# A change to a kernel

A Trainium2 kernel in raw Bass. Each change is traced through the code before it is run; then its result is given, and at the end why.

## The inputs

From the reference program:

~~~python
D_MODEL = 1024
BATCH = 1
SEQ = 256
DEPTH = 4
HEAD_DIM = 64
ROT_DIM = HEAD_DIM // 4
ROPE_THETA = 500000.0
N_MIXERS = 3
A_HEADS = D_MODEL // HEAD_DIM
A_KV_HEADS = 4
A_WINDOW = 128
WIN_BLK = 128
B_HEADS = D_MODEL // HEAD_DIM
B_GROUPS = ((128, 1), (512, 4), (2048, 16))
C_HEADS = D_MODEL // HEAD_DIM
MOBA_BLOCK = 256
MOBA_TOPK = 3
MOBA_QCHUNK = 16
D_FF = ((8 * D_MODEL + 3 * 256 - 1) // (3 * 256)) * 256
DN_ALPHA = (2 * DEPTH) ** 0.25
DN_BETA = (8 * DEPTH) ** -0.25
LN_EPS = 1e-5
NEG = -1e30
DEPTH_2 = 2
MEM_TOKENS = 256
N_BRANCH = 4
BRANCH_DIM = 512
CONV_DIM = 512
CONV_WIDTH = 3
DSA_HEADS = 8
DSA_HEAD_DIM = 64
IDX_HEADS = 8
IDX_DIM = 64
TOPK_MAX = 256
Q_BLOCK = 128
HG_HEADS = 4
HG_DK = 128
HG_DV = 128
HG_CHUNK = 64
MEM_HEADS = 4
MEM_HEAD_DIM = 128
ROT_DIM_2 = DSA_HEAD_DIM // 4
FFN_DIM = ((8 * D_MODEL // 3 + 255) // 256) * 256
EPS = 1e-6
IN_COLS = sum(SPLIT_SIZES)
_drawn_inputs = setup_inputs
def setup_inputs(seed=0):
    out = dict(first_inputs(seed))
    for name, value in second_inputs(seed + 1).items():
        if name != "x":
            out[name + "_2"] = value
    return out
def setup_inputs(seed=0):
    import zlib
    import numpy as np
    out = dict(_drawn_inputs(seed))
    spreads = {}
    factors = {'a_b_qkv': 2.876,
     'a_sinks': 5.562,
     'dsa_q_norm_2': 8.0,
     'dsa_k_norm_2': 8.0,
     'hgrn_lower_bounds_2': 4.111,
     'hgrn_out_norm_2': 5.581,
     'mem_norm_2': 8.0,
     'mem_q_norm_2': 8.0,
     'mem_k_norm_2': 8.0,
     'norm_ffn_2': 2.752}
    for name, (base, spread) in spreads.items():
        noise = np.random.default_rng([zlib.crc32(name.encode()), seed]).standard_normal(out[name].shape)
        drawn = base * np.exp(spread * noise) if base else spread * noise
        out[name] = __import__('jax').numpy.asarray(drawn.astype(out[name].dtype))
    for name, factor in factors.items():
        out[name] = (out[name] * factor).astype(out[name].dtype)
    return out
~~~

## The kernel

This version passes the check below. Parts that the changes do not touch are left out, as marked.

~~~python
from contextlib import ExitStack
import concourse.bass as bass
from concourse import mybir
import numpy as np
F32 = mybir.dt.float32
F32R = mybir.dt.float32r
I32 = mybir.dt.int32
ALU = mybir.AluOpType
ACT = mybir.ActivationFunctionType
AX = mybir.AxisListType
P = 128
SEQ, D = 256, 1024
T = SEQ // P
KC = D // P
NW = 512
# ... lines 16 to 18 left out
SLOTS = 3
HD, ROT = 64, 16
HALF = ROT // 2
THETA = 500000.0
DEPTH, DEPTH2 = 4, 2
ALPHA = (2 * DEPTH) ** 0.25
NEG = -1e30
TAKEN = -3e38
# ... lines 27 to 38 left out
PI_IN = 3.1415925
N_FIRST, N_LATE = 3, DEPTH2 * 9
SMALL = 64 + 64 + 64 + 8
class Steps:
    def __init__(self, eng, sem):
        self.eng, self.sem, self.n = eng, sem, 0
    def did(self, ins):
        ins.then_inc(self.sem, 1)
        self.n += 1
    def settle(self, but=0):
        self.eng.wait_ge(self.sem, self.n - but)
def build(nc, x_in, positions, ln_g, ln_b, a_w_qkv, a_b_qkv, a_sinks, a_w_o, a_b_o, b_w_qkv, b_w_o, c_w_qkv, c_w_o,
# ... lines 51 to 53 left out
    with ctx:
        def sb(name, shape, dt=F32):
            return ctx.enter_context(nc.sbuf_tensor(name, shape, dt))
        def sem(name):
            return ctx.enter_context(nc.semaphore(name))
# ... lines 59 to 74 left out
        sm = sb("sm", [P, 3, 768])
        pts = sb("pts", [P, 2, 768])
# ... lines 77 to 93 left out
        sk8 = sb("sk8", [P, 2, 16])
# ... lines 95 to 103 left out
        abo = arena[:, 5120:6144]
# ... lines 105 to 120 left out
        HSTATE = [blk(0)[:, 0:512], blk(0)[:, 512:1024], blk(2)[:, 0:512]]
# ... lines 122 to 127 left out
        banks = {n: ctx.enter_context(nc.psum_tensor(f"bank_{n}", [P, 512], F32))
                 for n in ("L0", "L1", "S0", "S1", "T0", "T1", "O0", "O1")}
        LB, SB, TB, OB = (["L0", "L1"], ["S0", "S1"], ["T0", "T1"], ["O0", "O1"])
        QB = SB + LB
        ACC = [["S0", "S1"], ["O0", "O1"]]
        raw_full = [[sem(f"raw_full{q}_{h}") for h in range(2)] for q in range(SLOTS)]
        hi_done, lo_done = sem("hi_done"), sem("lo_done")
        lin_done = sem("lin_done")
        aev, dev = sem("act_evacuated"), sem("dve_evacuated")
        draw_full = [sem("draw_full0"), sem("draw_full1")]
        dhi_done, dlo_done = sem("dhi_done"), sem("dlo_done")
        down_done = sem("down_done")
        sum_done = sem("sum_done")
        silu_done, h_done = sem("silu_done"), sem("hidden_done")
        tp_done = sem("transposed")
        thi_done, tlo_done = sem("thi_done"), sem("tlo_done")
        turn_done = sem("turn_done")
        rope_done = sem("rope_done")
# ... lines 146 to 152 stand in the diff
        in_full, out_full = sem("in_full"), sem("out_full")
        loaded, late_loaded = sem("loaded"), sem("late_loaded")
        gb_full, rows_full = sem("gb_full"), sem("rows_full")
        const_done = sem("const_done")
        trig = sem("trig")
        rel_done, rel_used = sem("rel_done"), sem("rel_used")
        sel_done = sem("sel_done")
        conv_done = sem("conv_done")
        hg_act, hg_dve, hg_pe = sem("hg_act"), sem("hg_dve"), sem("hg_pe")
        dve_step, act_step, pool_step = sem("dve_step"), sem("act_step"), sem("pool_step")
        stages = []
# ... lines 164 to 170 stand in the diff
            return st
        def load_gains(rows, after):
            add("gains", rows=rows, after=after)
            n["gb"] += len(rows)
        def split(src, ready, dst, nkc=KC, inside=False):
            st = add("split", src=src, ready=ready, dst=dst, nkc=nkc)
            st["deferred"] = inside
            n["tp"] += nkc // 2
            n["sg"] += nkc // 2
            return (tlo_done, [[st["at"]["sg"] + k // 2 + 1 for k in range(nkc)]] * T, dst)
        second, last_ffn = [None], [None]
        def finishes(w, t, last):
            n["lin"] += 1
# ... lines 184 to 190 stand in the diff
            second[0] = None
            if lhs:
                for half in range(2):
                    chunks.append(([(0, cols(weights, half * NW, (half + 1) * NW))], KC, NW))
                for t in range(T):
                    for half in range(2):
                        finishes(n["w"] + half, t, t == T - 1)
                n["w"] += 2
            else:
                last_ffn[0]["then"] = st
            n["dev"] += 2 * T
            n["stat"] += T
            n["xr"] += T
            n["tp"] += 2 * T
            n["sg"] += 2 * T
            second[0] = st
            return (tlo_done, [[st["at"]["sg"] + 2 * t + k // 4 + 1 for k in range(KC)] for t in range(T)], (xt_hi, xt_lo))
        def linear(lhs, loads, ncols, evac, nkc=KC, turned=False, func=ACT.Copy, narrow=None, after=(),
                   into=LB, mid=None, inside=None, **kw):
# ... lines 210 to 220 left out
        def pair(lhs, loads, evac, kws):
            st = add("pair", lhs=lhs, second=second[0], evac=evac, w=n["w"],
                     two=[dict(evac=evac, w=n["w"] + q, ncols=NW, turned=False, narrow=None, func=ACT.Copy, **kw)
# ... lines 224 to 239 left out
        def turn(src, ready, dst, nb_=4):
# ... lines 241 to 245 left out
            add("rope", buf=buf, nh=nh, table=table, after=after)
            n["rope"] += 1
            return (rope_done, n["rope"])
        def headnorm(buf, nh, hd, gain, after, gate=None):
            add("headnorm", buf=buf, nh=nh, hd=hd, gain=gain, after=after, gate=gate)
# ... lines 251 to 257 stand in the diff
                st["deferred"] = True
# ... lines 259 to 265 stand in the diff
                for row, (pieces, _, _) in enumerate(u["rows"]):
                    for mask, products in pieces:
                        width = sum(c for _, _, c in products)
                        if used + width > NW:
                            bank, used = bank + 1, 0
                        u["pieces"].append((row, off, width, bank, used, mask, products))
                        off, used = off + width, used + width
                u["cols"], u["banks"] = off, bank + 1
                per_bank = 3 * P if off > NW else NW
                u["turns"] = [(c, min(c + per_bank, off)) for c in range(0, off, per_bank)]
                bank0 += u["banks"]
                n["seg"] += u["banks"]
# ... lines 278 to 284 stand in the diff
            st = add("ffn", lhs=lhs, second=second[0], w=n["w"], d=n["d"], wu=w_up, wd=w_dn, alpha=alpha,
                     evacuate=evacuate, index=n["ffn"], mem=mem, then=None, mem_split=None)
            second[0], last_ffn[0] = None, st
            n["ffn"] += 1
            for j in range(FJ):
# ... lines 290 to 327 left out
        lhs = split(x, x_is, (xt_hi, xt_lo))
        for i in range(DEPTH):
            kind, j = i % 3, i // 3
            if kind == 0:
# ... lines 332 to 343 left out
                is_in = pair(lhs, [a_cols(2), a_cols(0)], "bias",
                             [dict(tk=tks[0], c=2, v=vv, inn=n["inn"]), dict(tk=tks[1], c=0, v=vv, inn=n["inn"])])
                if i == 0:
                    add("masks")
                k_ok = rope(heads(tks[0]), 8, 0, is_in[0])
                pair_end()
# ... lines 350 to 355 stand in the diff
                turn(tks[1], q_ok, qT[:, 0:4])
                first = (turn_done, n["turn"])
                behind = [turn(tk, ok, qT[:, 4:8])]
                units = []
                for h in range(16):
                    kv, rows = h // 4, []
                    for t in range(T):
                        m, nk = causal(1, t)
# ... lines 364 to 368 left out
                o_is = attention(units, HD ** -0.5, [(turn_done, n["turn"]), (dev, n["dev"])], first, behind, in_twos=True)
                wo, bias = a_w_o[j], True
            elif kind == 1:
# ... lines 372 to 374 left out
                def b_cols(which, g, half):
                    c0 = (g * 3 + which) * D + half * NW
                    return [(0, cols(b_w_qkv[j], c0, c0 + NW))]
                for half in range(2):
# ... lines 379 to 388 left out
                    for which, g in todo:
# ... lines 390 to 393 left out
                        st = linear(lhs, b_cols(which, g, half), NW, "act", dst=dst, after=after)
                        done = (aev, n["aev"])
                        if which < 2:
                            ok = rope(dst.rearrange("p t (h d) -> p t h d", d=HD), 8, 0, done)
                        for f in pend:
# ... lines 399 to 407 stand in the diff
                                [(masks[:, 2:4, :], prod[0:2]), (masks[:, 4, :], prod[2:3])]
# ... lines 409 to 415 stand in the diff
                kT = blk(2, 2048).rearrange("p (h s) -> p h s", s=SEQ)
                vv = blk(4, 2048).rearrange("p (t c) -> p t c", t=T)
                def c_cols(c):
                    return [(0, cols(c_w_qkv[j], c * NW, (c + 1) * NW))]
# ... lines 420 to 426 left out
                for c in range(2, 6):
                    which, half = c // 2, c % 2
# ... lines 429 to 438 left out
                units = []
                for h in range(16):
                    rows = []
                    for t in range(T):
                        m, nk = causal(0, t)
                        rows.append(([(m, [(head_ap(qT, h, t * P, t * P + P), head_ap(kT, h, 0, nk), nk)])],
                                     [vv[:, s, h * HD:h * HD + HD] for s in range(nk // P)],
                                     r[:, t, h * HD:h * HD + HD]))
                    units.append(dict(rows=rows, dv=HD, sink=None))
                o_is = attention(units, HD ** -0.5, [(aev, n["aev"])], (turn_done, n["turn"]), [st], in_twos=True)
                wo, bias = c_w_o[j], False
            load_gains([ln_g[i, 0], ln_b[i, 0]], [o_is, (x_ready, n["xr"])])
# ... lines 451 to 457 stand in the diff
                ffn(lhs, w_gate_up[i], w_down[i], ALPHA)
                lhs = renorm("layer", r, ALPHA)
                x_is = (x_ready, n["xr"])
            else:
                m = mem_rows(0, [x_is])
                m_is = (x_ready, n["xr"])
# ... lines 464 to 468 left out
        for l in range(DEPTH2):
# ... lines 470 to 480 left out
            sel = smflat[:, 1536:2048].rearrange("p (t c) -> p t c", t=T)
# ... lines 482 to 528 left out
            units = []
# ... lines 530 to 534 left out
            o_is = attention(units, 128 ** -0.5, [], (turn_done, n["turn"]), [], fill=[st], ps=ps2, rounds=6)
# ... lines 536 to 547 left out
            fill = [linear(lhs, w_cols(c0), NW, "act", turned=True, dst=blk(b_).rearrange("p (h s) -> p h s", s=SEQ), after=[])
# ... lines 549 to 623 left out
        full, count = [], [0] * SLOTS
        for w, (loads, _, _) in enumerate(chunks):
# ... lines 626 to 785 left out
        def _(act):
# ... lines 787 to 803 left out
            def rows_hi(st, t):
                for g in range(2):
                    q = st["at"]["tp"] + 2 * t + g
                    act.wait_ge(tp_done, q + 1)
                    act.activation(xt_hi[:, 4 * g:4 * g + 4, t * P:(t + 1) * P],
                                   banks[TB[q % 2]][:, :].rearrange("p (k s) -> p k s", s=P), ACT.Copy).then_inc(thi_done, 1)
            def group_hi(st, g):
                hi, q = st["dst"][0], st["at"]["tp"] + g
                act.wait_ge(tp_done, q + 1)
                act.activation(hi[:, 2 * g:2 * g + 2, :], banks[TB[q % 2]][:, :].rearrange("p (k s) -> p k s", s=SEQ),
                               ACT.Copy).then_inc(thi_done, 1)
            def evacuated(st, t, bank):
                act.wait_ge(lin_done, lin_at[st["w"], t])
                ps = banks[bank]
                if st["turned"]:
                    act.activation(st["dst"][:, 2 * t:2 * t + 2, :], ps[:, :].rearrange("p (h s) -> p h s", s=SEQ),
                                   st["func"]).then_inc(aev, 1)
                elif st["narrow"]:
# ... lines 822 to 825 left out
                    act.activation(iwb[:, t, :], ps[:, 192:200], ACT.Copy, scale=8 ** -0.5).then_inc(aev, 1)
                else:
                    act.activation(st["dst"][:, t, :], ps[:, 0:st["ncols"]], st["func"]).then_inc(aev, 1)
# ... lines 829 to 832 left out
            for st in stages:
# ... lines 834 to 842 left out
                elif st["kind"] == "bound_logs":
# ... lines 844 to 848 left out
                    act.activation(lbp[:, 5, :], lbp[:, 4, :], ACT.Ln, bias=1.0).then_inc(trig, 1)
# ... lines 850 to 890 left out
                elif st["kind"] == "turn":
                    for t in range(T):
                        act.wait_ge(tp_done, at["tp"] + t + 1)
                        act.activation(st["dst"][:, 0:st["nb"], t * P:t * P + P],
                                       banks[TB[(at["tp"] + t) % 2]][:, 0:st["nb"] * P].rearrange("p (h s) -> p h s", s=P),
                                       ACT.Copy).then_inc(turn_done, 1)
                elif st["kind"] == "attention":
                    U = st["units"]
                    def exps(i):
                        u, k = U[i], at["unit"] + i
                        act.wait_ge(nb_done, k + 1)
                        if u["sink"]:
                            j, h = u["sink"]
                            step.did(act.activation(es[:, k % 4, 0:len(u["rows"])], nb[:, k % 4, 0:len(u["rows"])], ACT.Exp,
                                                    bias=sinks[:, j, h:h + 1]))
                        for row in range(len(u["rows"])):
                            mine = [q for q in u["pieces"] if q[0] == row]
                            q = slice(mine[0][1], mine[-1][1] + mine[-1][2])
# ... lines 909 to 914 stand in the diff
                        act.wait_ge(pv_done, k + 1)
                        for row, (_, _, o) in enumerate(u["rows"]):
                            ins = act.activation(o, banks[OB[k % 2]][:, row * u["dv"]:(row + 1) * u["dv"]], ACT.Copy,
                                                 scale=rl[:, k % 4, row:row + 1])
                        ins.then_inc(o_done, 1)
                    steps = len(U) + 3
                    for late in st["fill"]:
                        after(late)
# ... lines 923 to 928 stand in the diff
                            split_hi(*split_at(st["fill"], i, steps))
                        for late, t in ends(st["fill"], i - 1, steps):
                            evacuated(late, t, LB[t])
                    for late, t in ends(st["fill"], steps - 1, steps):
                        evacuated(late, t, LB[t])
                elif st["kind"] == "ffn":
                    w0, d0 = st["w"], st["d"]
                    then, mem_split = st["then"], st["mem_split"]
                    def hi_down(j):
# ... lines 938 to 941 left out
                        for k in range(2):
                            act.activation(dhi[d % 2, k][:, :], draw[:, d % 2, k, :], ACT.Copy).then_inc(dhi_done, 1)
# ... lines 944 to 947 left out
                    def hidden_hi(j, t=None):
                        q = at["tp"] + j + (t == 1)
                        ts = slice(0, SEQ) if t is None else slice(t * P, (t + 1) * P)
                        act.wait_ge(tp_done, q + 1)
# ... lines 952 to 985 left out
                elif st["kind"] == "select":
# ... lines 987 to 989 left out
                    for e in range(4 * T):
                        t, k = e // 4, at["rel"] + e
                        nk = P * (t + 1)
                        act.wait_ge(s_done, at["seg"] + e + 1)
                        if k >= 2:
                            act.wait_ge(rel_used, k - 1)
                        act.activation(relu2[:, k % 2, :, 0:nk],
                                       banks[SB[(at["seg"] + e) % 2]][:, :].rearrange("p (h s) -> p h s", s=SEQ)[:, :, 0:nk],
                                       ACT.Relu, scale=HD ** -0.5).then_inc(rel_done, 1)
# ... lines 999 to 1001 left out
                elif st["kind"] == "decay_logs":
                    ha, hd_, hp = st["counts"]
                    act.wait_ge(aev, st["aev_z"])
# ... lines 1005 to 1008 left out
                    act.activation(blk(2), blk(2), ACT.Ln, bias=1.0).then_inc(hg_act, 1)
                elif st["kind"] == "decay_sums":
                    ha, hd_, hp = st["counts"]
                    if st["l"] > 0:
# ... lines 1013 to 1017 left out
                        act.activation(blk(7), blk(7), ACT.Ln, bias=1.0).then_inc(hg_act, 1)
# ... lines 1019 to 1029 left out
                elif st["kind"] == "hgrn":
                    ha, hd_, hp = st["counts"]
                    late = st["fill"]
                    for t in range(T):
                        act.wait_ge(tp_done, at["tp"] + t + 1)
# ... lines 1035 to 1040 left out
                    for t in range(T):
                        act.wait_ge(hg_pe, hp + T + 3 + t + 1)
                        act.activation(hyc[:, t, :], banks[OB[t]][:, :], ACT.Copy).then_inc(hg_act, 1)
        @block.vector
        def _(dve):
            step = Steps(dve, dve_step)
            splitting = [0]
            def split_lo(w, halves=(0, 1)):
                if w >= WIDE:
                    return
                _, nkc, ncols = chunks[w]
# ... lines 1052 to 1067 left out
            def group_lo(st, g):
                hi, lo = st["dst"]
                dve.wait_ge(thi_done, st["at"]["sg"] + g + 1)
                dve.tensor_tensor(lo[:, 2 * g:2 * g + 2, :],
                                  banks[TB[(st["at"]["tp"] + g) % 2]][:, :].rearrange("p (k s) -> p k s", s=SEQ),
                                  hi[:, 2 * g:2 * g + 2, :].bitcast(F32), ALU.subtract).then_inc(tlo_done, 1)
            def add_residual(st, t, h):
                dst, cs = st["dst"], slice(h * NW, (h + 1) * NW)
                if st["lhs"]:
                    dve.wait_ge(lin_done, lin_at[st["w"] + h, t])
# ... lines 1078 to 1089 stand in the diff
                    dve.wait_ge(dev, st["at"]["dev"] + 2 * t + h + 1)
                    step.did(dve.bn_stats(bns[:, t, h, :], st["dst"][:, t, h * NW:(h + 1) * NW]))
            def statistics(st, t):
                if st["norm"] == "layer":
                    step.settle()
# ... lines 1095 to 1097 left out
                    dve.tensor_tensor_reduce(out=smflat[:, 0:D], in0=st["dst"][:, t, :], in1=st["dst"][:, t, :], scale=1.0,
                                             scalar=0.0, op0=ALU.mult, op1=ALU.add,
                                             accum_out=vst[:, t:t + 1]).then_inc(var_done, 1)
# ... lines 1101 to 1104 left out
                    step.did(dve.scalar_tensor_tensor(out=x[:, t, :], in0=st["dst"][:, t, :], scalar=mv[:, t, 0:1],
                                                      in1=gb[:, 0, :], op0=ALU.subtract, op1=ALU.mult))
# ... lines 1107 to 1115 left out
                    dve.scalar_tensor_tensor(out=r[:, t, :], in0=st["dst"][:, t, :], scalar=rs[:, t:t + 1],
                                             in1=gb[:, 0, :], op0=ALU.mult, op1=ALU.mult).then_inc(x_ready, 1)
# ... lines 1118 to 1130 left out
            def biased(st, t, bank):
                dve.wait_ge(rows_full, 16 * st["inn"])
                dve.wait_ge(lin_done, lin_at[st["w"], t])
                ps, c0 = banks[bank], st["c"] * NW
                if st["c"] < 2:
                    dve.tensor_tensor(st["tk"][:, t, :], ps[:, :], abias[:, c0:c0 + NW], ALU.add).then_inc(dev, 1)
# ... lines 1137 to 1141 left out
                dve.tensor_tensor(st["v"][:, t, :], ps[:, 256:512], abias[:, c0 + 256:c0 + 512], ALU.add).then_inc(dev, 1)
# ... lines 1143 to 1151 left out
            def lifted(w, t, half, bank, held, first=False):
                gate, gate_is = held
                h0 = half * NW
                dve.wait_ge(aev, gate_is)
                dve.wait_ge(lin_done, lin_at[w, t])
                if first:
                    dve.tensor_tensor(r[:, t, h0:h0 + NW], gate[:, t, :], banks[bank][:, :], ALU.mult).then_inc(dev, 1)
# ... lines 1159 to 1162 left out
            for st in stages:
                at = st["at"]
                if st["kind"] == "setup":
# ... lines 1166 to 1199 left out
                    for dst, a in ((rope_s, r_), (rope_c, c_)):
                        ins = dve.tensor_scalar(dst[:, :, :, :].rearrange("p b t c -> p (b t c)"), a, PI_IN, -PI_IN,
# ... lines 1202 to 1204 left out
                    ins.then_inc(trig, 1)
# ... lines 1206 to 1253 left out
                elif st["kind"] == "pair":
                    a, b = st["two"]
                    split_upto(st["w"] + 1)
                    if st["evac"] == "bias":
                        biased(a, 0, LB[0])
                    if st["second"]:
                        rows_lo(st["second"], 1)
                    if st["evac"] == "bias":
                        biased(b, 0, LB[1])
# ... lines 1263 to 1268 stand in the diff
                elif st["kind"] == "renorm":
                    w = st["w"]
                    if st["lhs"]:
                        split_upto(w + 1)
                        if st["second"]:
# ... lines 1274 to 1300 left out
                elif st["kind"] == "rope":
# ... lines 1302 to 1306 left out
                    cs, sn = (f[:, st["table"]].unsqueeze(2).to_broadcast([P, T, nh, HALF]) for f in (rope_c, rope_s))
# ... lines 1308 to 1313 left out
                elif st["kind"] == "dup":
                    dve.wait_ge(rope_done, at["rope"])
                    dve.tensor_copy(st["buf"][:, :, :, HD:2 * HD], st["buf"][:, :, :, 0:HD]).then_inc(rope_done, 1)
                elif st["kind"] == "headnorm":
                    nh, hd = st["nh"], st["hd"]
                    dve.wait_ge(*st["after"])
                    dve.wait_ge(x_ready, at["xr"])
# ... lines 1321 to 1338 left out
                elif st["kind"] == "norms":
                    count = at["stat"]
                    if st["layer"]:
# ... lines 1342 to 1348 left out
                        for t in range(T):
                            dve.wait_ge(var_done, count + t + 1)
# ... lines 1351 to 1353 left out
                        for t in range(T):
                            dve.wait_ge(rstd_done, count + t + 1)
# ... lines 1356 to 1360 left out
                    if at["xr"]:
                        dve.wait_ge(x_ready, at["xr"])
# ... lines 1363 to 1365 left out
                    for t in range(T):
                        dve.wait_ge(rstd_done, count + t + 1)
                        dve.scalar_tensor_tensor(out=r[:, t, :], in0=x[:, t, :], scalar=rs[:, t:t + 1], in1=mix_gain,
                                                 op0=ALU.mult, op1=ALU.mult).then_inc(x_ready, 1)
                elif st["kind"] == "attention":
                    U = st["units"]
                    if at["sel"]:
                        dve.wait_ge(sel_done, at["sel"])
# ... lines 1374 to 1396 stand in the diff
                    def copies(i):
                        u, k = U[i], at["unit"] + i
# ... lines 1399 to 1404 stand in the diff
                    def reciprocal(i):
                        u, k = U[i], at["unit"] + i
                        count = len(u["rows"])
                        dve.wait_ge(p_done, k + 1)
                        if u["sink"]:
                            step.did(dve.tensor_tensor(ls[:, k % 4, 0:count], ls[:, k % 4, 0:count], es[:, k % 4, 0:count],
                                                       ALU.add))
                            step.settle()
                        dve.reciprocal(rl[:, k % 4, 0:count], ls[:, k % 4, 0:count]).then_inc(rl_done, 1)
# ... lines 1414 to 1424 left out
                elif st["kind"] == "ffn":
# ... lines 1426 to 1448 left out
                            dve.scalar_tensor_tensor(out=x[:, t, q], in0=x[:, t, q], scalar=st["alpha"],
                                                     in1=banks[ACC[t][h]][:, :], op0=ALU.mult, op1=ALU.add).then_inc(dev, 1)
# ... lines 1451 to 1465 left out
                    for j in range(2, FJ - 1):
# ... lines 1467 to 1472 left out
                        if st["mem"] and j == 4:
                            dve.wait_ge(rows_full, 16 * st["mem"]["inn"])
# ... lines 1475 to 1630 left out
                        step.did(dve.tensor_scalar(st["sel"][:, t, 0:P * (t + 1)], score[t][:, left, :], TAKEN / 2, NEG,
                                                   ALU.is_gt, ALU.mult))
                    for t in range(T):
                        step.settle(1 - t)
                        dve.tensor_tensor(st["sel"][:, t, 0:P * (t + 1)], st["sel"][:, t, 0:P * (t + 1)], causal(0, t)[0],
                                          ALU.add).then_inc(sel_done, 1)
        @block.tensor
        def _(pe):
            held = {}
            def take(bank):
                if bank in held:
                    pe.wait_ge(*held.pop(bank))
# ... lines 1643 to 1694 left out
            def three(bank, lhs, w, t, ks, first=False, rows=False):
                ready, values, (xh, xl) = lhs
                wh, wl = wide(whi, w, KC, NW), wide(wlo, w, KC, NW)
                for k in ks:
                    if rows and k % 2 == 0:
                        pe.wait_ge(ready, values[t][k + 1])
                    if first and k in (0, KC // 2):
                        pe.wait_ge(lo_done, 2 * w + 1 + (k > 0))
                    for q, (xx, ww) in enumerate(((xh, wh), (xl, wh), (xh, wl))):
                        mm = pe.matmul(banks[bank][:, :], xx[:, k, t * P:(t + 1) * P], ww[:, k, :],
                                       start=(k == 0 and q == 0), stop=(k == KC - 1 and q == 2))
                if ks[-1] == KC - 1:
                    mm.then_inc(lin_done, 1)
            def turn_group(st, g):
                pe.wait_ge(*st["ready"])
                name = TB[(st["at"]["tp"] + g) % 2]
                take(name)
                for k in range(2):
                    for t in range(T):
                        c0, o0 = (2 * g + k) * P, k * SEQ + t * P
                        mm = pe.transpose(banks[name][:, o0:o0 + P], st["src"][:, t, c0:c0 + P], ident[:, :])
                mm.then_inc(tp_done, 1)
                held[name] = (tlo_done, st["at"]["sg"] + g + 1)
            ALL, LATE = list(range(KC)), 6
            for st in stages:
# ... lines 1720 to 1740 left out
                elif st["kind"] == "lifts":
                    w = st["w"]
                    ready, values, (xh, xl) = st["lhs"]
                    for t in range(T):
                        for h in range(2):
# ... lines 1746 to 1748 left out
                            for k in range(4):
                                if t == 0 and k % 2 == 0:
                                    pe.wait_ge(ready, values[0][k + 1])
                                    pe.wait_ge(lo_done, 2 * (w + h) + 1 + k // 2)
                                for q, (xx, ww) in enumerate(((xh, wh), (xl, wh), (xh, wl))):
                                    mm = pe.matmul(banks[name][:, :], xx[:, k, t * P:(t + 1) * P], ww[:, k, :],
                                                   start=(k == 0 and q == 0), stop=(k == 3 and q == 2))
                            mm.then_inc(lin_done, 1)
# ... lines 1757 to 1782 left out
                elif st["kind"] == "attention":
                    U = st["units"]
                    pe.wait_ge(*st["first"])
                    def scores(i):
                        u, was = U[i], -1
                        for q, (row, off, width, bank, b0, m, products) in enumerate(u["pieces"]):
# ... lines 1789 to 1791 left out
                            for qq, kk, nk in products:
                                mm = pe.matmul(banks[name][:, b0:b0 + nk], qq, kk, start=True, stop=True)
                                b0 += nk
                            was = bank
                            if q + 1 == len(u["pieces"]) or u["pieces"][q + 1][3] != bank:
# ... lines 1797 to 1812 stand in the diff
                        for q, (c0, c1) in enumerate(u["turns"]):
                            name = TB[(u["tp0"] + q) % 2]
                            take(name)
# ... lines 1816 to 1827 stand in the diff
                                mm = pe.matmul(banks[name][:, row * u["dv"]:(row + 1) * u["dv"]],
                                               pts[:, k % 2, c * P:(c + 1) * P], v, start=(q == 0), stop=(q == len(vs) - 1))
                                c += 1
                        mm.then_inc(pv_done, 1)
                        held[name] = (o_done, k + 1)
# ... lines 1833 to 1848 left out
                elif st["kind"] == "ffn":
                    w0, d0, sg0, tp0, h0 = st["w"], st["d"], at["sg"], at["tp"], at["h"]
# ... lines 1851 to 1858 left out
                    def turned_hidden(j, t=None):
                        q = j + (t == 1)
                        name = TB[(tp0 + q) % 2]
                        pe.wait_ge(h_done, h0 + 1 + max(turn_of(j, t_) for t_ in ((0, 1) if t is None else (t,))))
                        take(name)
                        for k in range(2):
                            for t_ in ((0, 1) if t is None else (t,)):
                                o0 = k * SEQ + t_ * P if t is None else k * P
                                mm = pe.transpose(banks[name][:, o0:o0 + P], hid[:, j % 2, t_, k * P:(k + 1) * P], ident[:, :])
                        mm.then_inc(tp_done, 1)
                        held[name] = (tlo_done, sg0 + q + 1)
                    def down(j, t, ks=(0, 1)):
# ... lines 1871 to 1875 left out
                        for k in ks:
                            pe.wait_ge(dlo_done, 2 * d + k + 1)
                            for h in range(2):
                                n_ = slice(h * NW, (h + 1) * NW)
                                for q, (yy, ww) in enumerate(((yt_hi, dhi[d % 2, k][:, n_]), (yt_lo, dhi[d % 2, k][:, n_]),
                                                              (yt_hi, dlo[:, d % 2, k, n_]))):
                                    mm = pe.matmul(banks[ACC[t][h]][:, :], yy[:, 2 * b + k, t * P:(t + 1) * P], ww,
                                                   start=(j == 0 and k == 0 and q == 0),
                                                   stop=(j == FJ - 1 and k == 1 and q == 2))
                        if t == 1 and ks[-1] == 1:
                            mm.then_inc(down_done, 1)
                        elif j == FJ - 1 and t == 0:
                            mm.then_inc(sum_done, 1)
# ... lines 1889 to 2015 left out
~~~

## The check

Each version is built for the chip and then run in the instruction-level simulator with its race detector on. The run must end, and the outputs must be finite and agree with the reference within bounds. A version can fail by a data race, a semaphore race, a deadlock, NaN or inf, wrong values, a read of memory that it has not written, or a refusal by the build. The simulator fills memory that was never written with NaN and refuses most reads of bytes that still belong to an earlier tile. The race detector takes semaphore waits and drains, with what follows from them, as order. Queue order serves between TensorE's matmuls and transposes, except in the row-tile case below; on another engine it does not order a compute instruction's write after an earlier compute instruction's read, whatever the distance. It also counts as data races, when nothing orders them, two engines on one PSUM bank and 32-partition quadrant, reads included; two matmuls from different row tiles of one tiling mode into one bank and quadrant; and two Pool instructions in which different Q7 cores both read or both write the same 16 partitions, the cores being counted from each operand's start partition. A wait on an engine's compute instruction covers its earlier compute instructions. Most reads of SBUF or PSUM bytes last written under another tensor's name are refused, padding included.

## Change 1, to the kernel above

~~~diff
--- before.py
+++ after.py
@@ -146,7 +146,7 @@
         s_done = sem("s_done")
         ttr_done, nb_done = sem("ttr_done"), sem("nb_done")
         p_done = sem("p_done")
-        pt_done, rl_done = sem("pt_done"), sem("rl_done")
+        pt_done, pt_act_done, rl_done = sem("pt_done"), sem("pt_act_done"), sem("rl_done")
         pv_done, o_done = sem("pv_done"), sem("o_done")
         var_done, rstd_done = sem("var_done"), sem("rstd_done")
         x_ready = sem("x_ready")
@@ -164,7 +164,7 @@
         chunks = []
         lin_at, fin = {}, {}
         n = dict(lin=0, w=0, d=0, aev=0, dev=0, tp=0, sg=0, turn=0, rope=0, seg=0, unit=0, stat=0, ffn=0, gb=0,
-                 xr=0, h=0, ttr=0, p=0, pt=0, rel=0, conv=0, hga=0, hgd=0, hgp=0, sel=0, inn=0)
+                 xr=0, h=0, ttr=0, p=0, pt=0, pta=0, rel=0, conv=0, hga=0, hgd=0, hgp=0, sel=0, inn=0)
         def add(kind, **kw):
             st = dict(kind=kind, at=dict(n), deferred=False, **kw)
             stages.append(st)
@@ -184,7 +184,7 @@
             lin_at[w, t] = n["lin"]
             if last:
                 fin[w] = n["lin"]
-        def renorm(norm, dst, alpha, lhs=None, weights=None, bias=None):
+        def renorm(norm, dst, alpha, lhs=None, weights=None, bias=False):
             st = add("renorm", norm=norm, dst=dst, alpha=alpha, lhs=lhs, bias=bias, w=n["w"], gbv=n["gb"],
                      rows=x if norm == "layer" else r, second=second[0] if lhs else None,
                      when=[(x_ready, n["xr"] + t + 1) for t in range(T)])
@@ -251,7 +251,7 @@
             n["stat"] += 1
             n["rope"] += 1
             return (rope_done, n["rope"])
-        def attention(units, scale, ready, first, behind, lead=2, in_twos=False, fill=(), ps=sm, rounds=0):
+        def attention(units, scale, ready, first, behind, lead=2, in_twos=False, fill=(), ps=sm, rounds=0, shared=False):
             add("attention", units=units, scale=scale, ready=ready, first=first, behind=behind, lead=lead, in_twos=in_twos,
                 fill=fill, ps=ps, qb=SB if fill else QB, rounds=rounds)
             for st in behind:
@@ -259,7 +259,7 @@
             for st in fill:
                 st["kind"] = "fill"
             bank0 = 0
-            for u in units:
+            for i, u in enumerate(units):
                 u["bank0"] = bank0
                 u["seg0"], u["ttr0"], u["p0"], u["tp0"], u["pt0"] = n["seg"], n["ttr"], n["p"], n["tp"], n["pt"]
                 u["pieces"], off, bank, used = [], 0, 0, 0
@@ -278,7 +278,14 @@
                 n["ttr"] += len(u["pieces"])
                 n["p"] += 1
                 n["tp"] += len(u["turns"])
-                n["pt"] += len(u["turns"])
+                u["pta0"], u["by_act"] = n["pta"], [shared and q > 0 for q in range(len(u["turns"]))]
+                n["pta"] += sum(u["by_act"])
+                n["pt"] += len(u["turns"]) - sum(u["by_act"])
+                if in_twos:
+                    seg = u["seg0"] if i % 2 == 0 else seg
+                    u["segs"] = [seg + 2 * b + i % 2 + 1 for b in range(u["banks"])]
+                else:
+                    u["segs"] = [u["seg0"] + b + 1 for b in range(u["banks"])]
             n["unit"] += len(units)
             return (o_done, n["unit"])
         def ffn(lhs, w_up, w_dn, alpha, evacuate=False, mem=None):
@@ -350,6 +357,7 @@
                 q_ok = rope(heads(tks[1]), 8, 0, is_in[1])
                 turn(tks[0], k_ok, kT)
                 add("exp_table")
+                add("biased_rows", inn=n["inn"])
                 tk = next_tok()
                 linear(lhs, a_cols(1), NW, "bias", tk=tk, c=1, v=vv, inn=n["inn"])
                 ok = rope(heads(tk), 8, 0, (dev, n["dev"]))
@@ -399,9 +407,9 @@
                             turn(*f)
                         pend = [(dst, ok, (qT, kT)[which][g])] if which < 2 else []
                     units = []
-                    for h in range(8):
-                        hh = half * 8 + h
-                        for t in range(T):
+                    for pair_ in range(4):
+                        for t, h in [(t, h) for t in range(T) for h in (2 * pair_, 2 * pair_ + 1)]:
+                            hh = half * 8 + h
                             k0, nk = (P, P) if t == 0 else (0, SEQ)
                             prod = [(head_ap(qT[g], h, t * P, t * P + P), head_ap(kT[g], h, 0, nk), nk) for g in range(3)]
                             pieces = [(masks[:, 2:5, P:SEQ], prod)] if t == 0 else \
@@ -409,7 +417,7 @@
                             rows = [(pieces, [vv[g][:, s, h * HD:h * HD + HD] for g in range(3) for s in range(nk // P)],
                                      r[:, t, hh * HD:hh * HD + HD])]
                             units.append(dict(rows=rows, dv=HD, sink=None))
-                    o_is = attention(units, HD ** -0.5, [(aev, n["aev"])], (turn_done, n["turn"]), [st], lead=1)
+                    o_is = attention(units, HD ** -0.5, [(aev, n["aev"])], (turn_done, n["turn"]), [st], lead=1, in_twos=True, shared=True)
                 wo, bias = b_w_o[j], False
             else:
                 qT = blk(0, 2048).rearrange("p (h s) -> p h s", s=SEQ)
@@ -451,7 +459,7 @@
             lhs = split(r, o_is, (xt_hi, xt_lo))
             if i == 1:
                 add("bound_logs")
-            lhs = renorm("layer", r, ALPHA, lhs, wo, abo if bias else None)
+            lhs = renorm("layer", r, ALPHA, lhs, wo, bias)
             x_is = (x_ready, n["xr"])
             load_gains([ln_g[i, 1], ln_b[i, 1]], [x_is])
             if i < DEPTH - 1:
@@ -909,6 +917,15 @@
                             ins = act.activation(st["ps"][:, k % 3, q], st["ps"][:, k % 3, q], ACT.Exp, bias=nb[:, k % 4, row:row + 1],
                                                  scale=st["scale"], accum_out=ls[:, k % 4, row:row + 1])
                         ins.then_inc(p_done, 1)
+                    def copies(i):
+                        u, k = U[i], at["unit"] + i
+                        for q, (c0, c1) in enumerate(u["turns"]):
+                            if u["by_act"][q]:
+                                if k >= 2:
+                                    act.wait_ge(pv_done, k - 1)
+                                act.wait_ge(tp_done, u["tp0"] + q + 1)
+                                act.activation(pts[:, k % 2, c0:c1], banks[TB[(u["tp0"] + q) % 2]][:, 0:c1 - c0], ACT.Copy) \
+                                   .then_inc(pt_act_done, 1)
                     def evacuate(i):
                         u, k = U[i], at["unit"] + i
                         act.wait_ge(rl_done, k + 1)
@@ -923,6 +940,8 @@
                     for i in range(steps):
                         if i < len(U):
                             exps(i)
+                        if 2 <= i < len(U) + 2:
+                            copies(i - 2)
                         if i >= 3:
                             evacuate(i - 3)
                         if split_at(st["fill"], i, steps):
@@ -1078,12 +1097,9 @@
                     ps = banks[LB[h]]
                 else:
                     ps = banks[ACC[t][h]]
-                ins = dve.scalar_tensor_tensor(out=dst[:, t, cs], in0=x[:, t, cs], scalar=st["alpha"], in1=ps[:, :],
+                ins = dve.scalar_tensor_tensor(out=dst[:, t, cs], in0=x[:, t, cs],
+                                               scalar=1.0 if st["bias"] else st["alpha"], in1=ps[:, :],
                                                op0=ALU.mult, op1=ALU.add)
-                if st["bias"] is not None:
-                    step.did(ins)
-                    step.settle()
-                    ins = dve.tensor_tensor(dst[:, t, cs], dst[:, t, cs], st["bias"][:, cs], ALU.add)
                 ins.then_inc(dev, 1)
             def half_statistics(st, t, h):
                 if st["norm"] == "layer":
@@ -1263,6 +1279,12 @@
                     split_upto(st["w"] + 2)
                     if st["evac"] == "bias":
                         biased(a, 1, LB[0])
+                elif st["kind"] == "biased_rows":
+                    dve.wait_ge(rows_full, 16 * st["inn"])
+                    for t in range(T):
+                        step.did(dve.scalar_tensor_tensor(out=x[:, t, :], in0=x[:, t, :], scalar=ALPHA, in1=abo, op0=ALU.mult,
+                                                          op1=ALU.add))
+                    step.settle()
                 elif st["kind"] == "pair_end":
                     if st["of"]["evac"] == "bias":
                         biased(st["of"]["two"][1], 1, LB[1])
@@ -1374,23 +1396,19 @@
                     def maxima(i):
                         u, k = U[i], at["unit"] + i
                         count = len(u["rows"])
+                        least = sk8[:, u["sink"][0], u["sink"][1]:u["sink"][1] + 1] if u["sink"] else TAKEN
                         for q, (row, off, width, bank, b0, m, products) in enumerate(u["pieces"]):
-                            dve.wait_ge(s_done, u["seg0"] + bank + 1)
+                            dve.wait_ge(s_done, u["segs"][bank])
                             shape = (lambda f: f) if len(m.shape) == 2 else \
                                 (lambda f: f.rearrange("p (g c) -> p g c", g=len(products)))
                             dve.tensor_tensor_reduce(out=shape(st["ps"][:, k % 3, off:off + width]),
                                                      in0=shape(banks[st["qb"][(u["bank0"] + bank) % len(st["qb"])]][:, b0:b0 + width]), in1=m,
-                                                     scale=1.0, scalar=TAKEN, op0=ALU.add, op1=ALU.max,
+                                                     scale=1.0, scalar=least, op0=ALU.add, op1=ALU.max,
                                                      accum_out=mxs[:, k % 4, q:q + 1]).then_inc(ttr_done, 1)
                         dve.wait_ge(ttr_done, u["ttr0"] + len(u["pieces"]))
                         mx, one = mxs[:, k % 4, 0:count], mx1[:, k % 4, 0:count]
                         if len(u["pieces"]) > count:
                             step.did(dve.tensor_reduce(one, mxs[:, k % 4, 0:len(u["pieces"])], AX.X, ALU.max))
-                            step.settle()
-                            mx = one
-                        if u["sink"]:
-                            j, h = u["sink"]
-                            step.did(dve.tensor_tensor(one, mx, sk8[:, j, h:h + 1].to_broadcast([P, count]), ALU.max))
                             step.settle()
                             mx = one
                         dve.tensor_scalar(nb[:, k % 4, 0:count], mx, -st["scale"], None, ALU.mult).then_inc(nb_done, 1)
@@ -1399,6 +1417,8 @@
                         if k >= 2:
                             dve.wait_ge(pv_done, k - 1)
                         for q, (c0, c1) in enumerate(u["turns"]):
+                            if u["by_act"][q]:
+                                continue
                             dve.wait_ge(tp_done, u["tp0"] + q + 1)
                             dve.tensor_copy(pts[:, k % 2, c0:c1], banks[TB[(u["tp0"] + q) % 2]][:, 0:c1 - c0]) \
                                .then_inc(pt_done, 1)
@@ -1797,16 +1817,20 @@
                                 mm.then_inc(s_done, 1)
                                 held[name] = (ttr_done, u["ttr0"] + q + 1)
                     def scores_of_two(i):
-                        two = [(v, st["qb"][v["bank0"] % len(st["qb"])]) for v in U[i:i + 2]]
-                        for _, name in two:
-                            take(name)
-                        for q, pieces in enumerate(zip(*(v["pieces"] for v, _ in two))):
-                            for (v, name), (row, off, width, bank, b0, m, products) in zip(two, pieces):
-                                mm = pe.matmul(banks[name][:, b0:b0 + width], products[0][0], products[0][1],
-                                               start=True, stop=True)
-                                if q + 1 == len(v["pieces"]):
-                                    mm.then_inc(s_done, 1)
-                                    held[name] = (ttr_done, v["ttr0"] + q + 1)
+                        two = U[i:i + 2]
+                        name = lambda v, bank: st["qb"][(v["bank0"] + bank) % len(st["qb"])]
+                        for v in two:
+                            for bank in range(v["banks"]):
+                                take(name(v, bank))
+                        for q, pieces in enumerate(zip(*(v["pieces"] for v in two))):
+                            for e in range(len(pieces[0][6])):
+                                for v, (row, off, width, bank, b0, m, products) in zip(two, pieces):
+                                    qq, kk, nk = products[e]
+                                    b1 = b0 + sum(c for _, _, c in products[:e])
+                                    mm = pe.matmul(banks[name(v, bank)][:, b1:b1 + nk], qq, kk, start=True, stop=True)
+                                    if e + 1 == len(products) and (q + 1 == len(v["pieces"]) or v["pieces"][q + 1][3] != bank):
+                                        mm.then_inc(s_done, 1)
+                                        held[name(v, bank)] = (ttr_done, v["ttr0"] + q + 1)
                     def turned(i):
                         u, k = U[i], at["unit"] + i
                         pe.wait_ge(p_done, k + 1)
@@ -1816,12 +1840,15 @@
                             for c in range(c0, c1, P):
                                 mm = pe.transpose(banks[name][:, c - c0:c - c0 + P], st["ps"][:, k % 3, c:c + P], ident[:, :])
                             mm.then_inc(tp_done, 1)
-                            held[name] = (pt_done, u["pt0"] + q + 1)
+                            held[name] = (pt_act_done, u["pta0"] + sum(u["by_act"][:q + 1])) if u["by_act"][q] else \
+                                (pt_done, u["pt0"] + q + 1 - sum(u["by_act"][:q + 1]))
                     def values_(i):
                         u, k = U[i], at["unit"] + i
                         name = OB[k % 2]
                         take(name)
-                        pe.wait_ge(pt_done, u["pt0"] + len(u["turns"]))
+                        pe.wait_ge(pt_done, u["pt0"] + len(u["turns"]) - sum(u["by_act"]))
+                        if any(u["by_act"]):
+                            pe.wait_ge(pt_act_done, u["pta0"] + sum(u["by_act"]))
                         c = 0
                         for row, (_, vs, _) in enumerate(u["rows"]):
                             for q, v in enumerate(vs):
~~~

### Trace

1. The hunks, in order.
 - New semaphore `pt_act_done` and new count `n["pta"]`.
 - `renorm(..., bias=False)`: bias becomes a flag.
 - `attention(..., shared=False)`: each unit gains `pta0`, `by_act` and `segs`; `n["pt"]` grows only by the turns left to DVE.
 - New stage `biased_rows` after `exp_table` in A layers.
 - B units are reordered in head pairs and run with `in_twos=True, shared=True, lead=1`.
 - The `renorm` call passes `bias`.
 - ACT gets `copies`, from bank T0/T1 to `pts`, called at trip i for unit i-2.
 - `add_residual` loses its bias add and its settle, and uses scalar 1.0 when biased.
 - DVE gets `biased_rows`: x = ALPHA*x + abo.
 - `maxima` waits on `segs` and seeds the reduce with a slice of `sk8`; the sink max is removed. DVE `copies` skips `by_act` turns.
 - PE: `scores_of_two` handles several banks and products; `turned` and `values_` handle the two copy semaphores.

2. B shapes. At t=0 there is one piece of 3*128 = 384 columns: 1 bank, 1 turn. At t=1 the pieces are 512 (masks 2:4) and 256: 768 columns, 2 banks, turns (0,384) and (384,768). The new order is (t0,h0),(t0,h1),(t1,h0),(t1,h1), so both members of a two have the same piece structure and `zip` drops nothing. All 16 units per half still cover each (hh, t) once in `r`.

3. Banks. `fill` is empty, so qb = S0,S1,L0,L1. `bank0` runs 0,1,2,4,6,7,8,10. Two (0,1): S0,S1. Two (2,3): L0,L1 and S0,S1. Two (4,5): L0,L1. Two (6,7): S0,S1 and L0,L1. Can a two meet itself on a bank, leaving `take` stale? It uses at most four consecutive banks, all distinct. Heads of one two differ in parity, hence possibly in row tile, but write different banks. A bank that passes to the other head is reached through `take`, which waits for `ttr_done`, itself behind `s_done`. The row-tile collision that the Trainium skill's PSUM page warns of does not arise.

4. `s_done` counts. Two (2,3) has seg = 2 at its start. PE increments after piece 0 of unit 2 (3), piece 0 of unit 3 (4), piece 1 of unit 2 (5), piece 1 of unit 3 (6). `seg + 2 * b + i % 2 + 1` gives unit 2 [3,5] and unit 3 [4,6]. At t=0 the three products of one piece share one increment, issued at `e + 1 == len(products)`. A and C have one bank per unit (128+256 = 384), which gives seg+1 and seg+2, matching. `held` uses `ttr0+q+1`, and DVE works through units in order. The counts agree.

5. `pt` and `pta`. `tp0` runs 0,1,2,4,6,7,8,10. In unit 2, turn 0 is held on `pt0+1` and turn 1 on `(pt_act_done, pta0+1)`. `values_` waits for `pt0 + 2 - 1` and `pta0 + 1`. In unit 0, `by_act` is [False]: only `pt` is waited. Only ACT increments `pt_act_done`, in queue order, so no different increment can meet a wait.

6. `pts` reuse. ACT writes `pts[:, k % 2, 384:768]` after `pv_done >= k-1`, which covers the values of unit k-2. Previous writes to that slot precede those values, since PE waited for both semaphores. A later DVE writer in layer C waits for `pv_done` too. No open write remains.

7. DVE no longer waits for turn 1 of a t=1 unit. Can `maxima(k)` overwrite `ps[:, k % 3, 384:768]` while PE still transposes unit k-3? Only k = 2 mod 4 has both k-3 and k at t=1, for example 6 after 3. `maxima(6)` waits for `s_done` of two (6,7). Its matmuls follow turned(3) on PE if that two is issued less than two twos ahead; a wait on a PE instruction covers earlier ones. Units 5 and 9 write only columns 0:384, whose turn 0 DVE still awaited. The PE main loop is left out.

8. Deadlock. ACT runs exps(i), then copies(i-2), then evacuate(i-3). Turned(3) needs bank T1, held by unit 2's turn 1, copied by ACT on trip 4 after exps(4). Exps(4) needs scores(4). Is that issued before turned(3)? The two (4,5) starts at step 4, ahead of turned(3); its banks L0,L1 need only `maxima(2)`. Turned(5) takes T1 behind ACT copies(3), after exps(5), whose scores came with unit 4. Turned(6) takes T1 behind DVE copies(5), and scores 6,7 come at step 6 after `maxima(5)`. The last trip: ACT `copies` stops at i = 17 for unit 15, `evacuate` at i = 18. The chain advances under that placement. How the left-out loop combines `lead=1` with `in_twos` is not shown: a call at an odd unit would mix t=0 with t=1. No printed line shows that it does.

9. `biased_rows`. Who still reads x? For i=0 PE transposes x in `split`; DVE's `group_lo` waits for `thi_done`, which ACT raises after `tp_done`. For i=3 `rows_lo(st["second"], 1)` sits in the `pair` stage, earlier in program order; the analogous ACT helper `rows_hi` waits for `tp_done`. The lines of `rows_lo` itself are left out. The later A linears read xt, not x. `abo` is read behind `rows_full` at `16 * st["inn"]`, the count `biased` uses; its old read was later still, so it was live throughout. `step.settle()` orders the new x before `add_residual`.

10. Values in `add_residual`. A: 1.0*x + ps with x already ALPHA*x + abo, the same sum as before. B and C: `bias` False gives `alpha`. The FFN `renorm` takes the default False. Both A layers, i=0 and i=3, add the stage once. The removed settle ordered only the removed second add; `half_statistics` waits for `dev`.

11. Sink seed. `scalar=least` is a [P,1] fp32 slice of `sk8`, a pointer scalar, which the Trainium skill allows on VectorE; only in0 is from PSUM. With `op1=ALU.max` and accumulator seed sk8, each row gives max(scores, sink), equal to the removed maximum. TAKEN was the seed in the same place. `sk8` was already read by DVE in this loop; its writer is left out.

12. Does removing that block expose `mxs` reuse? The read of `mx` is now by the `nb` write, which increments `nb_done`; ACT's exps waits for it, and DVE's `reciprocal` then waits for `p_done`. `mxs` slot k%4 returns four units later, after that wait if the reciprocal runs within three units. C units use exactly this form with two rows and no sink.

13. ACT `copies` operands: PSUM fp32 into SBUF, at most 384 columns inside one bank, legal for ScalarE. DVE and ACT read alternate T banks, and PE rewrites each only after its own reader's semaphore, so no two engines share one.

14. Nothing followed to a failure. The riskiest new access is ACT's share of the `pts`/T-bank traffic; `values_` waiting for `pt_act_done` at `pta0 + sum(by_act)` and `held` in `turned` close it. The remaining doubt is the unseen loop using `lead=1` with twos, and the unseen builder's handling of a pointer seed. The forecast is a pass.

Verdict before the run: it passes the check (chance of passing: 77 in 100).

### Result

The version passed the check. It also gave the right result on a Trainium2 chip.

## Why change 1 passed

A near version failed with a data race:

~~~text
PsumBankConflict: PSUM bank conflict (core 0): DVE READ(bank_L1) and the earlier PE WRITE(bank_L1) both use PSUM bank 1, partitions 0-31, and nothing orders them: the earlier instruction is PE instruction #1783 and engine DVE is only synchronized with PE instructions through #1782.
Prior Instruction I-10462 :  PE Matmult out=[dt.float32@bank_L1_set:[[512, 128], [1, 256]]] in=[dt.float32@arena_set+5120:[[9216, 64], [1, 256]], dt.float32@arena_set+2176:[[9216, 64], [1, 128]]] start_tensor_calc=True stop_tensor_calc=True tile_size=(64, 128) tile_position=(0, 0)  update:S[s_done]++1
[cut]
~~~

From that version to this one:

~~~diff
--- before.py
+++ after.py
@@ -260,5 +260,5 @@
                 st["kind"] = "fill"
             bank0 = 0
-            for u in units:
+            for i, u in enumerate(units):
                 u["bank0"] = bank0
                 u["seg0"], u["ttr0"], u["p0"], u["tp0"], u["pt0"] = n["seg"], n["ttr"], n["p"], n["tp"], n["pt"]
@@ -282,4 +282,9 @@
                 n["pta"] += sum(u["by_act"])
                 n["pt"] += len(u["turns"]) - sum(u["by_act"])
+                if in_twos:
+                    seg = u["seg0"] if i % 2 == 0 else seg
+                    u["segs"] = [seg + 2 * b + i % 2 + 1 for b in range(u["banks"])]
+                else:
+                    u["segs"] = [u["seg0"] + b + 1 for b in range(u["banks"])]
             n["unit"] += len(units)
             return (o_done, n["unit"])
@@ -1394,5 +1399,5 @@
                         least = sk8[:, u["sink"][0], u["sink"][1]:u["sink"][1] + 1] if u["sink"] else TAKEN
                         for q, (row, off, width, bank, b0, m, products) in enumerate(u["pieces"]):
-                            dve.wait_ge(s_done, u["seg0"] + bank + 1)
+                            dve.wait_ge(s_done, u["segs"][bank])
                             shape = (lambda f: f) if len(m.shape) == 2 else \
                                 (lambda f: f.rearrange("p (g c) -> p g c", g=len(products)))
~~~

The place where it could most easily have broken is DVE's wait for a score bank. `scores_of_two` interleaves two units, so `s_done` no longer rises unit by unit. For two (2,3) the count, taken from the start of the attention stage, stands at 2 and then reaches 3 for unit 2's first bank, 4 for unit 3's first, 5 for unit 2's second and 6 for unit 3's second. `u["segs"] = [seg + 2 * b + i % 2 + 1 ...]` gives [3,5] and [4,6], and `dve.wait_ge(s_done, u["segs"][bank])` waits on those values.

The near version waited for `u["seg0"] + bank + 1`, so unit 2's second bank was awaited at 4, when only the first banks of units 2 and 3 were certain. The message fits: DVE reads `bank_L1` while synchronized only through PE #1782, and #1783 is a 256-column matmul at `tile_position=(0, 0)` that updates `s_done`. That is likely the second piece of unit 2, or of unit 10, which has the same banks; the message does not name the unit.

Two rules decide the case. The code fixes the order of the increments. The Trainium skill says that two engines on one PSUM bank and quadrant must be ordered by semaphore, and that a collision gives wrong data. The passing version gave the right result on a chip; the near version's chip behaviour is not run.

The trace in hindsight. The forecast was right. Step 4 decided it: its 3, 4, 5, 6 and [3,5], [4,6] recount correctly and are exactly what the near version lacked.

Step 13 is false where it says "ACT and DVE read alternate T banks": T1 is read by DVE for units 1 and 5 and by ACT for turn 1 of units 2 and 3. The `held` entry in `turned` and `take` order them.

Steps 7 and 8 rest on the left-out PE main loop. Step 4's bank count for A and step 9's `rows_lo` also rest on left-out lines, and step 11's pointer seed on a writer not printed. The pass settles step 14's two doubts for this build: how `lead=1` combines with twos, and the pointer seed.

To carry over. When matmuls of several units are interleaved on the PE, list the semaphore increments in the new issue order and recompute every consumer's wait value per bank, because a count derived from unit-by-unit order can be met by the other unit's bank.
